# A change to a kernel

A Trainium2 kernel in raw Bass. Each change is traced through the code before it is run; then its result is given, and at the end why.

## The inputs

From the reference program:

~~~python
D_MODEL = 1024
BATCH = 1
SEQ = 1024
DEPTH = 1
DEC_BATCH = 8
DEC_SEQ = 1
PAST_LEN = 8192
PAGE_SIZE = 128
MIX_WIDTH = D_MODEL
SB_WIDTH = MIX_WIDTH // 2
SSM_WIDTH = MIX_WIDTH - SB_WIDTH
SB_HEAD_DIM = 64
SB_HEADS = SB_WIDTH // SB_HEAD_DIM
SB_BIAS_INIT = -8.0
SSM_GROUP = 16
SSM_GROUPS = SSM_WIDTH // SSM_GROUP
SSM_STATE = 64
D_FF = 2816
N_MEM = 256
X_HEADS = 4
X_HEAD_DIM = D_MODEL // X_HEADS
Q_BLOCK = 128
EPS = 1e-6
DT_MIN = 0.001
DT_MAX = 0.1
A_RE_CLIP = -1e-4
kernel_name = 'hymba_stickbreak_s5_macaron_step'
F32 = jnp.float32
~~~

The reference program's inputs, by name, type and shape:

~~~text
x_prompt: float32 [1, 1024, 1024]
x_sample: float32 [8, 1, 1024]
cache_k: float32 [1, 640, 128, 8, 64]
cache_v: float32 [1, 640, 128, 8, 64]
state_ssm_re: float32 [1, 8, 32, 64]
state_ssm_im: float32 [1, 8, 32, 64]
cache_mem_k: float32 [1, 8, 256, 4, 256]
cache_mem_v: float32 [1, 8, 256, 4, 256]
page_table: int32 [8, 64]
mem_prompt: float32 [1, 256, 1024]
g_ffn1: float32 [1, 1024]
w_ffn1_gate: float32 [1, 1024, 2816]
w_ffn1_up: float32 [1, 1024, 2816]
w_ffn1_down: float32 [1, 2816, 1024]
g_mix: float32 [1, 1024]
w_in: float32 [1, 1024, 2048]
sb_bias: float32 [1, 8]
ssm_a_re: float32 [1, 32, 64]
ssm_a_im: float32 [1, 32, 64]
ssm_log_dt: float32 [1, 32]
ssm_b_re: float32 [1, 32, 64, 16]
ssm_b_im: float32 [1, 32, 64, 16]
ssm_c_re: float32 [1, 32, 16, 64]
ssm_c_im: float32 [1, 32, 16, 64]
ssm_d: float32 [1, 512]
w_glu: float32 [1, 512, 512]
b_glu: float32 [1, 512]
g_sb_out: float32 [1, 512]
g_ssm_out: float32 [1, 512]
w_out: float32 [1, 1024, 1024]
g_xattn: float32 [1, 1024]
g_mem: float32 [1, 1024]
w_xq: float32 [1, 1024, 1024]
w_xk: float32 [1, 1024, 1024]
w_xv: float32 [1, 1024, 1024]
w_xo: float32 [1, 1024, 1024]
g_ffn2: float32 [1, 1024]
w_ffn2_gate: float32 [1, 1024, 2816]
w_ffn2_up: float32 [1, 1024, 2816]
w_ffn2_down: float32 [1, 2816, 1024]
g_final: float32 [1024]
~~~

## The kernel

This version passes the check below. Parts that the changes do not touch are left out, as marked.

~~~python
import math
from contextlib import ExitStack
import concourse.bass as bass
from concourse import mybir
from concourse.alu_op_type import AluOpType as ALU
F32 = mybir.dt.float32
F32R = mybir.dt.float32r
I32 = mybir.dt.int32
ACT = mybir.ActivationFunctionType
AX = mybir.AxisListType
ds = bass.ds
P = 128
EPS = 1e-6
KD = 8
NP = 1024
NS = 8
NT = NP + NS
D = 1024
FF = 2816
# ... lines 20 to 26 left out
class Stream:
# ... lines 28 to 32 left out
    def credits_dve(self, dve):
        dve.sem_inc(self.lo_done, RAW_RING)
    def load(self, eng, n, c, src, shape=None):
        eng.wait_ge(self.lo_done, n + 1)
        dst = self.k.raw[:, c % RAW_RING, 0:self.width]
        if shape:
            dst = dst.rearrange("p (k m) -> p k m", k=shape)
        eng.dma_start(dst, src).then_inc(self.landed[c % RAW_RING], 16)
    def hi(self, act, n, c, turn, free=None, used=None):
# ... lines 42 to 44 left out
        act.activation(self.k.whi[c % W_RING][:, 0:self.width], self.k.raw[:, c % RAW_RING, 0:self.width], ACT.Copy).then_inc(self.hi_done, 1)
    def lo(self, dve, n, c):
        dve.wait_ge(self.hi_done, n + 1)
        dve.tensor_tensor(self.k.wlo[c % W_RING][:, 0:self.width], self.k.raw[:, c % RAW_RING, 0:self.width],
                          self.k.whi[c % W_RING][:, 0:self.width].bitcast(F32), ALU.subtract).then_inc(self.lo_done, 1)
    def ready(self, pe, n):
        pe.wait_ge(self.lo_done, n + 1 + RAW_RING)
def each_unit(eng, count, body):
    full = count // 6
    if full > 1:
        with eng.Fori(0, full) as i:
            for c in range(6):
                body(i * 6 + c, c, i * 3 + (c // 2 + 1))
    elif full:
# ... lines 59 to 62 left out
def three_passes(pe, out, whi, wlo, rhi, rlo, first, last):
    pe.matmul(out, whi, rhi, start=first, stop=False)
    pe.matmul(out, whi, rlo, start=False, stop=False)
    return pe.matmul(out, wlo, rhi, start=False, stop=last)
class Norm:
# ... lines 68 to 73 left out
    def act(self, act):
# ... lines 75 to 84 left out
        for t in range(len(self.tiles) + 1):
# ... lines 86 to 98 left out
            elif self.lo is not None:
# ... lines 100 to 108 left out
    def dve(self, v):
# ... lines 110 to 117 left out
        for m in range(total):
            t, k = divmod(m, B)
# ... lines 120 to 143 left out
class Late:
# ... lines 145 to 149 left out
    def at(self, m):
        t, k = divmod(m, KD)
# ... lines 152 to 207 left out
class Project:
    def __init__(self, k, name, count, src, hi, lo, tiles, banks, blocks=KD, late=None):
# ... lines 210 to 213 left out
        self.drained = k.sem(f"{name}_drained")
        assert 6 * len(tiles) % len(banks) == 0 and (count < 12 or count % 6 >= 3)
    def bank(self, c, t):
        return self.banks[(c * len(self.tiles) + t) % len(self.banks)]
    def units(self, eng, body):
# ... lines 219 to 221 left out
        else:
            each_unit(eng, self.count, body)
    def sp(self, sp):
        self.units(sp, lambda n, c, turn: self.w.load(sp, n, c, self.src(n, c, turn - 1), self.blocks))
    def credits_dve(self, v):
        self.w.credits_dve(v)
    def credits_drain(self, eng):
        eng.sem_inc(self.drained, len(self.banks))
    def act(self, act, drain=None, ahead=True):
        T = len(self.tiles)
        def hi(n, c, turn):
            self.w.hi(act, n, c, turn, self.summed, n * T + T)
        def step(n, c, turn):
            self.half = turn - 1
            if drain:
                for t, (t0, size) in enumerate(self.tiles):
                    act.wait_ge(self.summed, n * T + (t + 1 + W_RING * T))
                    drain(n, c, t, t0, size, self.bank(c, t))
# ... lines 240 to 270 left out
    def dve(self, v, drain=None, ahead=True):
        T = len(self.tiles)
        def step(n, c, turn):
            if drain:
                for t, (t0, size) in enumerate(self.tiles):
# ... lines 276 to 278 left out
                    drain(n, c, t, t0, size, self.bank(c, t))
# ... lines 280 to 284 left out
    def pe(self, pe):
        T = len(self.tiles)
        pe.sem_inc(self.summed, W_RING * T)
        def step(n, c, turn):
            self.w.ready(pe, n)
            for t, (t0, size) in enumerate(self.tiles):
                pe.wait_ge(self.drained, n * T + (t + 1))
                for k in range(self.blocks):
                    if self.late and n == 0:
                        self.late.operand(pe, t, k)
                    i = three_passes(pe, self.k.ps[self.bank(c, t)][:, 0:size],
                                     self.k.whi[c % 3][:, k * P:(k + 1) * P], self.k.wlo[c % 3][:, k * P:(k + 1) * P],
                                     self.hi_[:, k, t0:t0 + size], self.lo_[:, k, t0:t0 + size], k == 0,
                                     k == self.blocks - 1)
                i.then_inc(self.summed, 1)
                if self.late and n == 1:
                    self.late.sums(pe, t)
        self.units(pe, step)
class Timetable:
    PER_GROUP = 12
    TICKS = 132
    PERIOD = 15
    CHUNKS = 32
    QUADS = 16
    V_TICKS = 13
    WEIGHED_HERE = 6
# ... lines 311 to 319 stand in the diff
    def quads(self, t):
        b, at = divmod(t - self.VALUES - (self.PERIOD - 1), self.PERIOD)
        if not (0 <= b < self.WEIGHED_HERE and at < self.V_TICKS):
            return range(0)
        return range(b * self.QUADS + at * self.QUADS // self.V_TICKS,
                     b * self.QUADS + (at + 1) * self.QUADS // self.V_TICKS)
    def weighed(self, t, after):
        b = self.sample(t, after)
        return None if b is None or b >= self.WEIGHED_HERE else b
    def quads_before(self, t):
        return sum(len(self.quads(x)) for x in range(t))
class Decode:
    PAGES = 64
    KC = 2
    KR = 4
    VR = 8
    def __init__(self, k, name):
        self.k, a = k, k.a
        self.keys = a["cache_k"].rearrange("g p n -> p g n")
        self.values = a["cache_v"].rearrange("g p n -> p g n")
        self.kt = k.at(f"{name}_kt", [P, self.KR, self.KC * 512])
        self.vt = k.at(f"{name}_vt", [P, self.VR, 512])
        self.q = k.at(f"{name}_q", [P, 512])
# ... lines 343 to 351 left out
        self.pages = k.at(f"{name}_pages", [1, NS * self.PAGES], I32)
# ... lines 353 to 356 left out
        self.v_in = [k.sem(f"{name}_v_in{r}") for r in range(self.VR)]
# ... lines 358 to 367 left out
        self.v_used = k.sem(f"{name}_v_used")
# ... lines 369 to 371 left out
    def load_tables(self, sp):
        sp.dma_start(self.pages[:, :], self.k.a["page_table"].rearrange("b g -> (b g)").rearrange("(a n) -> a n", a=1)).then_inc(self.tables_in, 16)
        sp.dma_start(self.bias[:, :], self.k.a["sb_bias"].rearrange("(a n) -> a n", a=1).to_broadcast([P, NS])).then_inc(self.tables_in, 16)
        sp.wait_ge(self.tables_in, 32)
    def load_k(self, sp, n):
        b, c = divmod(n, 32)
# ... lines 378 to 383 left out
        for j in range(self.KC):
            at = b * self.PAGES + c * self.KC + j
            page = sp.value_load(self.pages[0:1, at:at + 1], min_val=0, max_val=639)
            sp.dma_start(self.kt[:, n % self.KR, j * 512:(j + 1) * 512], self.keys[:, ds(page, 1), :]).then_inc(self.k_in[n % self.KR], 16)
# ... lines 388 to 403 left out
    def load_v(self, pool, n):
        if n >= self.VR:
            pool.wait_ge(self.v_used, n // 4 - self.VR // 4 + 1)
        page = pool.value_load(self.pages[0:1, n:n + 1], min_val=0, max_val=639)
        pool.dma_start(self.vt[:, n % self.VR], self.values[:, ds(page, 1), :]).then_inc(self.v_in[n % self.VR], 16)
    def score(self, v, n):
        b, c = divmod(n, 32)
# ... lines 411 to 440 left out
        last = 8 * (self.PAGES - 1)
# ... lines 442 to 452 left out
    def own_heads(self, v, b):
        v.wait_ge(self.v_used, (b + 1) * 16)
# ... lines 455 to 468 left out
    def weights(self, act, b):
# ... lines 470 to 473 left out
        elif b:
            act.wait_ge(self.v_used, b * 16)
# ... lines 476 to 493 left out
    def weigh(self, pe, n):
        b, quad = divmod(n, 16)
        if quad == 0:
# ... lines 497 to 499 left out
        for c in range(4):
            p = n * 4 + c
            pe.wait_ge(self.v_in[p % self.VR], (p // self.VR + 1) * 16)
            i = pe.matmul(self.k.ps[6][32 * c:32 * c + 32, :], self.w[:, quad * 32:(quad + 1) * 32], self.vt[:, p % self.VR],
                          start=quad == 0, stop=quad == 15)
        i.then_inc(self.v_used, 1)
# ... lines 506 to 511 left out
class Values:
    VR = 8
    FIRST = Timetable.WEIGHED_HERE
    COUNT = NS - FIRST
    BANKS = (6, 7)
    def __init__(self, k, vt, w, own, mask, pages):
        self.k, self.vt, self.w, self.own, self.mask, self.pages = k, vt, w, own, mask, pages
        self.values = k.a["cache_v"].rearrange("g p n -> p g n")
        self.pages_in, self.weights_in, self.consts, self.v_used, self.own_done, self.columns_done, self.stored = (
            k.sem(f"late_v_{s}") for s in ("pages_in", "weights_in", "consts", "used", "own_done", "columns", "stored"))
        self.v_in = [k.sem(f"late_v_in{r}") for r in range(self.VR)]
    def load_pages(self, sp):
        sp.dma_start(self.pages[:, :], self.k.a["page_table"][self.FIRST:NS].rearrange("b g -> (b g)").rearrange("(a n) -> a n", a=1)).then_inc(self.pages_in, 16)
    def load_weights(self, sp):
        sp.wait_ge(self.k.weights_kept, 16 * self.COUNT)
        for b in range(self.COUNT):
            sp.dma_start(self.w[:, b], self.k.ws_dram[b]).then_inc(self.weights_in, 16)
    def prepare(self, pool):
        pool.memset(self.mask[:, :], 1.0).then_inc(self.consts, 1)
        for c in range(4):
            rows = self.mask[32 * c:32 * c + 32, :]
            pool.wait_ge(self.consts, 1 + 2 * c)
            pool.affine_select(out=rows, in_=rows, compare_op=ALU.is_ge, fill=0.0, base=512 * c,
                               pattern=[[1, 512]], channel_multiplier=-64).then_inc(self.consts, 1)
            pool.wait_ge(self.consts, 2 + 2 * c)
# ... lines 537 to 547 stand in the diff
            pe.wait_ge(self.weights_in, 16 * self.COUNT)
        for c in range(4):
            p = n * 4 + c
            pe.wait_ge(self.v_in[p % self.VR], (p // self.VR + 1) * 16)
            i = pe.matmul(self.k.ps[self.BANKS[b]][32 * c:32 * c + 32, :], self.w[:, b, quad * 32:(quad + 1) * 32],
                          self.vt[:, p % self.VR], start=quad == 0, stop=quad == 15)
        i.then_inc(self.v_used, 1)
    def own_heads(self, v, b):
        v.wait_ge(self.consts, 9)
        v.wait_ge(self.v_used, (b + 1) * 16)
        v.tensor_tensor(self.own[:, b], self.k.ps[self.BANKS[b]], self.mask[:, :], ALU.mult).then_inc(self.own_done, 1)
    def columns(self, pe, b):
        pe.wait_ge(self.own_done, b + 1)
        for j in range(4):
            i = pe.matmul(self.k.ps[self.BANKS[b]][:, j:j + 1], self.own[:, b, j * P:(j + 1) * P], self.k.ones[:, 0:1],
                          start=True, stop=True)
        i.then_inc(self.columns_done, 1)
    def store(self, act, b):
        act.wait_ge(self.columns_done, b + 1)
        act.activation(self.k.osT[:, :, self.FIRST + b:self.FIRST + b + 1],
                       self.k.ps[self.BANKS[b]][:, 0:4].rearrange("p (k a) -> p k a", a=1), ACT.Copy).then_inc(self.stored, 1)
class Kernel:
    def __init__(self, nc, a, o):
# ... lines 571 to 576 left out
    def at(self, name, shape, dt=F32):
# ... lines 578 to 583 left out
    def persistent(self):
# ... lines 585 to 588 left out
        self.whi = [self.at(f"whi{s}", [P, D], F32R) for s in range(W_RING)]
# ... lines 590 to 597 left out
        self.ps = [self.psum[:, b * 512:(b + 1) * 512] for b in range(8)]
# ... lines 599 to 611 left out
    def samples_ahead(self):
        nc, a, o, ps, place = self.nc, self.a, self.o, self.ps, self.place
        CH, RING, NFF, FB = 256, 5, FF // 256, FF // P
        T, L, C, G = 16, 8, 16, 32
# ... lines 616 to 667 left out
        order = [("rows", 0)]
# ... lines 669 to 676 left out
        at = {item: n for n, item in enumerate(order)}
        bank_of = lambda item: ps[5 + at[item] % 2]
        groups_of = lambda i: slice(i // 2 * 8 + i % 2, i // 2 * 8 + 8, 2)
        names = ("consts", "x_in", "rows_in", "dt_in", "b_in", "c_in", "d_in", "used", "x_ps", "x_sb", "squared", "sums", "rooted",
                 "inverse", "h", "acc_sb", "pre_ps", "silu", "g", "turned", "taken", "v", "act", "kg_added", "delta", "moved",
# ... lines 682 to 690 left out
        with nc.Block() as block:
# ... lines 692 to 746 left out
            def _(act):
# ... lines 748 to 768 left out
                def silu(c):
                    act.wait_ge(q["pre_ps"], c + 1)
                    act.activation(sg[:, c], small(c)[:, 0:2 * NS], ACT.Silu)
                    act.activation(up[:, c], small(c)[:, 2 * NS:4 * NS], ACT.Copy).then_inc(q["silu"], 1)
# ... lines 773 to 795 left out
                for c in range(NFF):
# ... lines 797 to 800 left out
                    if c:
                        silu(c - 1)
# ... lines 803 to 811 left out
                silu(NFF - 1)
# ... lines 813 to 816 left out
                def hi(m):
                    t, k = divmod(m, KD)
# ... lines 819 to 843 left out
            def _(v):
# ... lines 845 to 985 left out
                v.wait_ge(q["silu"], NFF)
# ... lines 987 to 1033 left out
            def _(pe):
# ... lines 1035 to 1052 left out
                def pre(c):
                    pe.wait_ge(q["acc_sb"], c + 1)
                    if c >= 2:
                        pe.wait_ge(q["silu"], c - 1)
# ... lines 1057 to 1137 left out
                def out_rows(b):
# ... lines 1139 to 1141 left out
                    elif b >= 2:
                        pe.wait_ge(q["rows_sb"], b - 1)
                    mm(ps[5 + b % 2][0:NS, :], sel[:, :], ac[:, b], start=True, stop=True).then_inc(q["rows_ps"], 1)
                for c in range(8):
                    n = IN0 + c
                    if c == 4:
                        pe.wait_ge(q["p_scaled"], 2 * KD)
                    pe.wait_ge(landed[n % RING], 16 * (n // RING + 1))
                    for k in range(KD):
                        r = 32 * (k % 4)
                        i = mm(ps[BANKS_IN[c // 2]][r:r + 32, c % 2 * CH:(c % 2 + 1) * CH], hT[:, 1, k], wide_view(n)[:, k], start=k < 4, stop=k >= 4)
                    i.then_inc(q["used"], 1)
                    if c % 2 and c > 1:
                        out_rows(c // 2 - 1)
                out_rows(3)
    def ffn1(self):
        nc, a, ps = self.nc, self.a, self.ps
        self.cursor = self.arena
        name, tiles, gate, up, down = "ffn", PROMPT_TILES, a["w_ffn1_gate"], a["w_ffn1_up"], a["w_ffn1_down"]
        T, N, GROUPS, DOWNS, DR = 2, NP, FF // 256, 2 * KD, 2
        plan = Timetable()
        hhi, hlo = self.hhi, self.hlo
        self.cursor += 2 * 4 * KD * N
        ghi = self.at(f"{name}_ghi", [P, 2, N], F32R)
# ... lines 1166 to 1172 stand in the diff
        up_ps = self.sem(f"{name}_up_ps")
        silu = self.sem(f"{name}_silu")
        g_done = self.sem(f"{name}_g_done")
        g_hi = self.sem(f"{name}_g_hi")
        g_lo = self.sem(f"{name}_g_lo")
        down_ps = self.sem(f"{name}_down_ps")
        drained = self.sem(f"{name}_drained")
        def weight_unit(n):
            i, c = divmod(n, 6)
            if c < 4:
                return (gate, up)[c % 2].rearrange("(k p) n -> p k n", p=P)[:, :, i * 256 + c // 2 * P:i * 256 + (c // 2 + 1) * P], 8
            return down.rearrange("(b p) n -> p b n", p=P)[:, i * 2 + c - 4:i * 2 + c - 3, :], 1
        def split_in(t):
            i, at = divmod(t, plan.PER_GROUP)
            if at == 0:
                return [i * 6 + 1, i * 6 + 2] if i else [2]
            n = {2: 3, 4: 4, 6: 5, 8: 6}.get(at)
            return [] if n is None or i * 6 + n >= GROUPS * 6 else [i * 6 + n]
        ticks = range(plan.TICKS)
        with nc.Block() as block:
            @block.sync
            def _(sp):
                def load(n):
                    if n < GROUPS * 6:
                        src, parts = weight_unit(n)
                        w.load(sp, n, n % 6, src, parts)
                d.load_tables(sp)
                for n in range(4):
                    load(n)
                for n in range(d.KR):
                    d.load_k(sp, n)
                for t in ticks:
                    for n in split_in(t):
                        load(n + RAW_RING)
                    for n in plan.chunks(t):
                        if n + d.KR < NS * plan.CHUNKS:
                            d.load_k(sp, n + d.KR)
            @block.gpsimd
            def _(pool):
                d.prepare(pool)
                begun = 0
                for t in ticks:
                    until = min(4 * plan.quads_before(t) + d.VR, plan.WEIGHED_HERE * d.PAGES)
                    for n in range(begun, until if t >= plan.PERIOD + 2 else 0):
# ... lines 1217 to 1219 left out
            def _(act):
                act.sem_inc(silu, T)
# ... lines 1222 to 1226 left out
                def silu_tile(i, f, t):
                    act.wait_ge(gate_ps, i * (2 * T) + (f * T + t + 1))
                    act.wait_ge(g_done, i * (2 * T) + (f * T + t + 1))
                    act.activation(sg[:, t], ps[GATE[t]], ACT.Silu).then_inc(silu, 1)
                def g_hi_tile(i, f, t):
                    act.wait_ge(g_done, i * (2 * T) + (f * T + t + 1 + T))
                    act.wait_ge(down_ps, i * DOWNS + 1)
# ... lines 1234 to 1241 left out
                for t in ticks:
                    i, at = divmod(t, plan.PER_GROUP)
                    base = i * (2 * T)
                    if at == 0:
                        if i:
                            hi(i * 6 + 1, down_ps, i * DOWNS + 1)
                        hi(i * 6 + 2, down_ps, i * DOWNS + 1)
                    elif at == 1:
                        silu_tile(i, 0, 0)
                    elif at == 2:
                        silu_tile(i, 0, 1)
                        hi(i * 6 + 3, gate_ps, base + T)
                    elif at == 3:
                        g_hi_tile(i, 0, 0)
                    elif at == 4:
                        g_hi_tile(i, 0, 1)
                        hi(i * 6 + 4, up_ps, base + T)
                    elif at == 5:
                        silu_tile(i, 1, 0)
                    elif at == 6:
                        silu_tile(i, 1, 1)
                        hi(i * 6 + 5, gate_ps, base + 2 * T)
                    elif at == 7:
                        g_hi_tile(i, 1, 0)
                    elif at == 8:
                        hi(i * 6 + 6, up_ps, base + 2 * T)
                        g_hi_tile(i, 1, 1)
                    beside(t)
                for t in range(plan.TICKS, plan.TICKS + plan.PERIOD):
                    beside(t)
                act.wait_ge(self.weights_kept, 16 * (NS - plan.WEIGHED_HERE))
            @block.vector
            def _(v):
# ... lines 1275 to 1281 stand in the diff
                    v.wait_ge(up_ps, i * (2 * T) + (f * T + t + 1))
                    v.wait_ge(silu, i * (2 * T) + (f * T + t + 1 + T))
                    v.wait_ge(g_lo, i * (2 * T) + (f * T + t + 1))
                    v.tensor_tensor(gt[:, t], sg[:, t], ps[UP[t]], ALU.mult).then_inc(g_done, 1)
                def g_lo_tile(i, f, t):
                    v.wait_ge(g_hi, i * (2 * T) + (f * T + t + 1))
                    part = slice(t * 512, (t + 1) * 512)
                    v.tensor_tensor(glo[:, f, part], gt[:, t], ghi[:, f, part].bitcast(F32), ALU.subtract).then_inc(g_lo, 1)
                def beside(t):
                    if (b := plan.sample(t, plan.SOFT)) is not None:
                        d.softplus(v, b)
                    if (b := plan.sample(t, plan.LATER)) is not None:
                        d.later_pages(v, b)
                    if (b := plan.sample(t, plan.LOGW)) is not None:
                        d.log_weights(v, b)
                    if (b := plan.weighed(t, plan.OWN)) is not None:
                        d.own_heads(v, b)
                def drain(i, m):
# ... lines 1300 to 1306 stand in the diff
                    chunks = iter(plan.chunks(t))
                    tiles_down = iter(range(4 * (at - 8), 4 * (at - 7)) if at >= 8 else ())
                    def drain_next():
                        m = next(tiles_down, None)
                        if m is not None:
                            drain(i, m)
                    def score_next():
                        n = next(chunks, None)
                        if n is not None:
                            d.score(v, n)
                            drain_next()
                            d.score_heads(v, n)
                            drain_next()
                    if at in (3, 4):
                        g_tile(i, 0, at - 3)
                    elif at in (7, 8):
                        g_tile(i, 1, at - 7)
                    for n in split_in(t):
                        w.lo(v, n, n % 6)
                    beside(t)
                    score_next()
                    if at in (4, 5):
                        g_lo_tile(i, 0, at - 4)
                    elif at in (7, 8):
                        g_lo_tile(i, 1, at - 7)
                    score_next()
                    score_next()
                    for m in tiles_down:
                        drain(i, m)
                    if (b := plan.sample(t, 0)) is not None:
                        d.add_bias(v, b)
                for t in range(plan.TICKS, plan.TICKS + plan.PERIOD):
                    beside(t)
            @block.tensor
            def _(pe):
                pe.sem_inc(down_ps, 1)
                def unit_tile(i, c, t):
                    f, is_up = divmod(c, 2)
                    if t == 0:
# ... lines 1346 to 1351 stand in the diff
                                            hlo[:, k, t * 512:(t + 1) * 512], k == 0, k == KD - 1)
                    last.then_inc(up_ps if is_up else gate_ps, 1)
                def down_tile(i, m):
                    t, k = divmod(m, KD)
                    if m == 0:
                        w.ready(pe, i * 6 + 4)
# ... lines 1358 to 1366 stand in the diff
                def beside(t):
                    for n in plan.quads(t):
                        d.weigh(pe, n)
                    if (b := plan.weighed(t, plan.COLUMNS)) is not None:
                        d.columns(pe, b)
                    if (b := plan.sample(t, plan.SUMS)) is not None:
                        d.page_sums(pe, b)
                    if (b := plan.sample(t, plan.TRI)) is not None:
                        d.within_page(pe, b)
                for t in ticks:
                    i, at = divmod(t, plan.PER_GROUP)
                    if at < 8:
                        unit_tile(i, at // 2, at % 2)
                    else:
                        for m in range(4 * (at - 8), 4 * (at - 7)):
                            down_tile(i, m)
                    beside(t)
                for t in range(plan.TICKS, plan.TICKS + plan.PERIOD):
                    beside(t)
    def ffn(self, name, tiles, gate, up, down, gain):
        nc, a, ps = self.nc, self.a, self.ps
        self.cursor = self.arena
        T = len(tiles)
        N = tiles[-1][0] + tiles[-1][1]
        GROUPS = FF // 256
# ... lines 1392 to 1399 left out
        DR = 2
        GATE = list(range(T))
        UP = list(range(T, 2 * T))
        DOWN = [2 * T, 2 * T + 1]
# ... lines 1404 to 1409 left out
        late = Late(self, f"{name}_n", tiles, lambda k, t0, n: self.xT[:, k, t0:t0 + n],
                    lambda k: self.gains[:, gain, k:k + 1], hhi, hlo, square, acc, root, mean, DOWN)
# ... lines 1412 to 1415 left out
        silu = self.sem(f"{name}_silu")
        g_done = self.sem(f"{name}_g_done")
# ... lines 1418 to 1420 left out
        drained = self.sem(f"{name}_drained")
        added = self.sem(f"{name}_added")
        def gate_unit(wt, i, f):
            return wt.rearrange("(k p) n -> p k n", p=P)[:, :, ds(i * 256 + f * P, P)]
        def down_unit(i, f):
            return down.rearrange("(b p) n -> p b n", p=P)[:, ds(i * 2 + f, 1), :]
        def groups(eng, body):
            body(0, False)
            with eng.Fori(1, GROUPS - 1) as i:
                body(i, False)
            body(GROUPS - 1, True)
        with nc.Block() as block:
            @block.sync
            def _(sp):
                def body(i, last):
                    def unit(c, j, e):
                        if j is None or isinstance(j, int) and j > GROUPS - 1:
                            return
                        if c < 4:
                            w.load(sp, j * 6 + c, c, gate_unit((gate, up)[c % 2], j, c // 2), 8)
                        else:
                            w.load(sp, j * 6 + c, c, down_unit(j, c - 4), 1)
# ... lines 1443 to 1447 left out
                for c in range(4):
                    w.load(sp, c, c, gate_unit((gate, up)[c % 2], 0, c // 2), 8)
                groups(sp, body)
            @block.gpsimd
            def _(pool):
                pool.sem_inc(added, DR)
                def body(i, last):
                    for m in range(TILES_DOWN):
                        t, k = divmod(m, KD)
                        t0, n = tiles[t]
                        x = self.xT[:, k, t0:t0 + n]
                        pool.wait_ge(drained, i * TILES_DOWN + (m + 3))
                        pool.tensor_tensor(x, x, dt_[:, m % DR, 0:n], ALU.add).then_inc(added, 1)
                groups(pool, body)
            @block.scalar
            def _(act):
                act.sem_inc(silu, T)
                act.sem_inc(drained, 2)
# ... lines 1466 to 1474 left out
                def silus(i, f):
                    for t, (t0, n) in enumerate(tiles):
                        act.wait_ge(gate_r, i * (2 * T) + (f * T + t + 1 + T))
                        act.wait_ge(g_done, i * (2 * T) + (f * T + t + 1))
                        act.activation(sg[:, t, 0:n], gr[:, t, 0:n], ACT.Silu).then_inc(silu, 1)
                def g_his(i, f):
                    for t, (t0, n) in enumerate(tiles):
                        act.wait_ge(g_done, i * (2 * T) + (f * T + t + 1 + T))
                        act.wait_ge(down_ps, i * TILES_DOWN + 1)
                        act.activation(ghi[:, f, t0:t0 + n], gt[:, t, 0:n], ACT.Copy).then_inc(g_hi, 1)
                def body(i, last):
# ... lines 1486 to 1496 left out
                    for m in range(TILES_DOWN):
# ... lines 1498 to 1500 left out
                        act.activation(dt_[:, m % DR, 0:n], ps[DOWN[m % 2]][:, 0:n], ACT.Copy,
                                       scale=0.5).then_inc(drained, 1)
# ... lines 1503 to 1506 left out
            def _(v):
                w.credits_dve(v)
                v.sem_inc(g_done, T)
                v.sem_inc(g_lo, T)
                v.sem_inc(gate_r, T)
                v.sem_inc(up_r, T)
# ... lines 1513 to 1519 left out
                def gates(i, f):
                    for t, (t0, n) in enumerate(tiles):
# ... lines 1522 to 1524 left out
                        v.wait_ge(silu, i * (2 * T) + (f * T + t + 1))
                        v.tensor_tensor(gr[:, t, 0:n], ps[GATE[t]][:, 0:n], late.inverse_rms(t), ALU.mult).then_inc(gate_r, 1)
                def gs(i, f):
                    for t, (t0, n) in enumerate(tiles):
                        v.wait_ge(up_ps, i * (2 * T) + (f * T + t + 1))
                        v.wait_ge(g_lo, i * (2 * T) + (f * T + t + 1))
                        v.tensor_tensor(gt[:, t, 0:n], ps[UP[t]][:, 0:n], late.inverse_rms(t), ALU.mult).then_inc(up_r, 1)
                    for t, (t0, n) in enumerate(tiles):
                        v.wait_ge(silu, i * (2 * T) + (f * T + t + 1 + T))
                        v.wait_ge(up_r, i * (2 * T) + (f * T + t + 1 + T))
                        v.tensor_tensor(gt[:, t, 0:n], gt[:, t, 0:n], sg[:, t, 0:n], ALU.mult).then_inc(g_done, 1)
# ... lines 1536 to 1554 left out
            def _(pe):
                pe.sem_inc(down_ps, 1)
                def unit(i, c):
                    f, is_up = divmod(c, 2)
                    w.ready(pe, i * 6 + c)
                    for t, (t0, n) in enumerate(tiles):
                        pe.wait_ge(up_r if is_up else gate_r, i * (2 * T) + (f * T + t + 1))
                        bank = (UP if is_up else GATE)[t]
                        for k in range(KD):
                            if isinstance(i, int) and i == 0 and c == 0:
                                late.operand(pe, t, k)
                            last = three_passes(pe, ps[bank][:, 0:n], self.whi[c % 3][:, k * P:(k + 1) * P],
# ... lines 1567 to 1571 left out
                def body(i, last):
# ... lines 1573 to 1576 left out
                    for m in range(TILES_DOWN):
                        t, k = divmod(m, KD)
# ... lines 1579 to 1581 left out
                        pe.wait_ge(drained, i * TILES_DOWN + (m + 1))
                        for f in range(2):
                            j = three_passes(pe, ps[DOWN[m % 2]][:, 0:n], self.whi[1 + f][:, k * P:(k + 1) * P],
# ... lines 1585 to 1588 left out
    def project_in(self):
# ... lines 1590 to 1600 left out
        proj = Project(self, "in", 16, lambda n, c, half: a["w_in"].rearrange("(k p) n -> p k n", p=P)[:, :, ds(n * P, P)],
                       hhi, hlo, PROMPT_TILES, [0, 1, 2, 3, 4, 5], late=late)
        with nc.Block() as block:
# ... lines 1604 to 1610 left out
            def _(v):
                proj.credits_dve(v)
                proj.credits_drain(v)
                def drain(n, c, t, t0, size, bank):
                    v.tensor_tensor(self.qkvu[:, n, t0:t0 + size], self.ps[bank][:, 0:size], late.inverse_rms(t),
                                    ALU.mult).then_inc(proj.drained, 1)
# ... lines 1617 to 1620 left out
    def attention(self):
        nc, a, o, ps = self.nc, self.a, self.o, self.ps
# ... lines 1623 to 1640 left out
        S = {n: self.sem(f"at_{n}") for n in names}
# ... lines 1642 to 1658 left out
        with nc.Block() as block:
# ... lines 1660 to 1749 left out
            def _(pe):
# ... lines 1751 to 1766 left out
                def turn(item):
                    n = number[item]
                    if n >= 2:
                        before = items[n - 2]
                        if before[0] == "rows":
                            pe.wait_ge(S["v_rows" if before[2] else "k_rows"], before[1] * 2 + before[3] + 1)
                        else:
                            pe.wait_ge(S["taken"], sum(x[0] == "turn" for x in items[:n - 1]))
# ... lines 1775 to 1787 left out
                def values(s):
# ... lines 1789 to 1793 left out
                    pe.wait_ge(S["taken"], sum(x[0] == "turn" for x in items[:number[of_step(s)[-1]] + 1]))
# ... lines 1795 to 1802 left out
                for i in range(STEPS + 3):
# ... lines 1804 to 1812 left out
                    if i >= 3:
                        values(i - 3)
    def ssm(self):
        nc, a, o, ps = self.nc, self.a, self.o, self.ps
        T, L, C, G = 16, 8, 16, 32
# ... lines 1818 to 1835 left out
        S = [place("s_S0", [P, T, SW], 33), place("s_S1", [P, T, SW], 21, ring=True)]
# ... lines 1837 to 1842 left out
        late_v = Values(self, place("s_vt", [P, Values.VR, 512], 99), place("s_vw", [P, Values.COUNT, 512], 41.25),
                        place("s_vown", [P, Values.COUNT, 512], 56), place("s_vmask", [P, 512], 29.25, ring=True),
                        place("s_vpages", [1, Values.COUNT * 64], 80.125, I32))
        glu = Project(self, "glu", 4, lambda n, c, half: a["w_glu"].rearrange("(k p) n -> p k n", p=P)[:, :, n * P:(n + 1) * P],
                      ghi, glo, ALL_TILES, [0, 1, 2, 3, 4, 5], blocks=4)
        names = ("gm_in", "rot_in", "ck_in", "smalls_in", "u_in", "toep_in", "cleared", "quad", "taken", "v", "ystores", "split_hi",
                 "split_lo", "gated")
        q = {n: self.sem(f"s_{n}") for n in names}
        groups_of = lambda i: slice(i // 2 * 8 + i % 2, i // 2 * 8 + 8, 2)
        quads, kinds = 0, {}
        for kind, n in (("U", 8), ("X", 11), ("gsum", 16), ("final", 1), ("y", 8), ("ysample", 8), ("turn", 9)):
            kinds[kind] = quads
            quads += n
        with nc.Block() as block:
            @block.sync
            def _(sp):
                late_v.load_pages(sp)
                sp.wait_ge(q["cleared"], 1)
                sp.dma_start(Us[0:NS, :, 0], self.us_dram.rearrange("b (g c) -> b g c", c=C)).then_inc(q["u_in"], 16)
                sp.dma_start(Us[32:32 + NS, :, L - 1], self.us_dram.rearrange("b (g c) -> b g c", c=C)).then_inc(q["u_in"], 16)
                for i in range(2):
                    sp.dma_start(gm[i][:, :, :].rearrange("p t n -> p (t n)"), self.gm_dram[i]).then_inc(q["gm_in"], 16)
                for i in range(2):
                    sp.dma_start(rot[i][:, :, :].rearrange("p t n -> p (t n)"), self.rot_dram[i]).then_inc(q["rot_in"], 16)
                sp.dma_start(smalls[:, :], self.smalls_dram).then_inc(q["smalls_in"], 16)
                for i in range(2):
                    sp.dma_start(ck[i][:, :, :, :].rearrange("p t k c -> p (t k c)"), self.ck_dram[i]).then_inc(q["ck_in"], 16)
                sp.wait_ge(q["cleared"], 2)
                taps = self.kg_dram.rearrange("c (g n) -> c g n", g=G)
                for l in range(L):
# ... lines 1873 to 1878 stand in the diff
                for j, dst in enumerate(("ssm_re_sample", "ssm_im_sample")):
                    sp.dma_start(o[dst].rearrange("b (t x) -> (b t) x", x=P), srows[:, 2 + j]).then_inc(q["ystores"], 16)
                sp.wait_ge(q["taken"], kinds["turn"])
                glu.sp(sp)
                sp.wait_ge(q["ystores"], 64)
            @block.gpsimd
            def _(pool):
                pool.memset(Us[:, :, :], 0.0).then_inc(q["cleared"], 1)
# ... lines 1887 to 1894 stand in the diff
                def take(kind, i, out, in_, func=ACT.Copy, last=True, **kw):
                    act.wait_ge(q["quad"], kinds[kind] + i + 1)
                    ins = act.activation(out, in_, func, **kw)
                    if last:
                        ins.then_inc(q["taken"], 1)
                def bank(kind, i):
                    return ps[(kinds[kind] + i) % 4]
                for i in range(8):
                    take("U", i, U[:, :, i], bank("U", i).rearrange("p (g c) -> p g c", c=C))
                for i in range(11):
                    n = min(3, G - 3 * i)
                    take("X", i, X[:, 3 * i:3 * i + n].rearrange("p g n -> p (g n)"), bank("X", i)[:, 0:n * XW])
                for i in range(16):
                    b = bank("gsum", i)[:, 0:2 * XW].rearrange("p (i n) -> p i n", i=2)
                    for j in range(2):
                        take("gsum", i, S[j][:, i, 1:SW], b[:, j, 0:P], last=False)
                    take("gsum", i, gsm[:, :, i], b[:, :, XW - NS:XW])
                take("final", 0, srows[0:T, 0:2].rearrange("p i x -> p (i x)"), bank("final", 0)[0:T, 0:2 * P], last=False)
                take("final", 0, srows[:, 2:4].rearrange("p i x -> p (i x)"), bank("final", 0)[:, 2 * P:4 * P])
                for i in range(8):
                    take("y", i, yg[:, :, :].rearrange("p l (g c) -> p g l c", c=C)[:, groups_of(i)],
                         bank("y", i).rearrange("p (g l c) -> p g l c", g=4, l=L), ACT.Gelu_apprx_tanh)
                for i in range(8):
                    take("ysample", i, ys[:, :].rearrange("p (g c) -> p g c", c=C)[:, groups_of(i)],
                         bank("ysample", i)[0:NS].rearrange("p (g n) -> p g n", g=4)[:, :, 0:C], ACT.Gelu_apprx_tanh)
                for b in range(Values.COUNT):
                    late_v.store(act, b)
                for i in range(8):
                    take("turn", i, gT[:, :, i:NP:L], bank("turn", i).rearrange("p (k n) -> p k n", k=4))
                take("turn", 8, gT[:, :, NP:NT], bank("turn", 8)[:, 0:4 * NS].rearrange("p (k n) -> p k n", k=4))
                act.wait_ge(q["taken"], kinds["turn"] + 9)
# ... lines 1926 to 1928 left out
                def gate(n, c, tt, t0, size, bank_):
# ... lines 1930 to 1932 left out
                    act.activation(sig[:, m % 2, 0:size], ps[bank_][:, 0:size], ACT.Sigmoid,
                                   bias=self.b_glu[:, n:n + 1]).then_inc(glu.drained, 1)
                glu.act(act, gate, ahead=False)
            @block.vector
            def _(v):
# ... lines 1938 to 1960 left out
                v.wait_ge(q["taken"], kinds["gsum"] + 16)
# ... lines 1962 to 1986 left out
                for b in range(Values.COUNT):
                    late_v.own_heads(v, b)
# ... lines 1989 to 1991 left out
                def gated(n, c, tt_, t0, size, bank_):
                    m = n * 3 + tt_
                    v.wait_ge(glu.drained, 6 + m + 1)
# ... lines 1995 to 1998 left out
            def _(pe):
                def quad(kind, i):
                    n = kinds[kind] + i
# ... lines 2002 to 2004 left out
                def done(ins):
                    ins.then_inc(q["quad"], 1)
                mm, turn = pe.matmul, pe.transpose
                for l in range(8):
                    b = quad("U", l)
# ... lines 2010 to 2012 left out
                pe.wait_ge(q["taken"], kinds["X"])
                pe.wait_ge(q["u_in"], 32)
                for i in range(11):
                    b = quad("X", i)
# ... lines 2017 to 2021 left out
                pe.wait_ge(q["taken"], kinds["gsum"])
                pe.wait_ge(q["gm_in"], 32)
                for t_ in range(T):
                    b = quad("gsum", t_)
# ... lines 2026 to 2029 left out
                quads_of_values = iter(range(Values.COUNT * 16))
                def weigh(count):
                    for _ in range(count):
                        n = next(quads_of_values, None)
                        if n is not None:
                            late_v.weigh(pe, n)
                weigh(14)
                pe.wait_ge(q["v"], self.ssm_states)
                b = quad("final", 0)
# ... lines 2039 to 2045 left out
                for kind in ("y", "ysample"):
                    for i in range(8):
                        b = quad(kind, i)
# ... lines 2049 to 2064 left out
                for b in range(Values.COUNT):
                    late_v.columns(pe, b)
                pe.wait_ge(q["taken"], kinds["turn"])
                for l in range(8):
                    b = quad("turn", l)
# ... lines 2070 to 2072 left out
                b = quad("turn", 8)
# ... lines 2074 to 2076 left out
                pe.wait_ge(q["taken"], kinds["turn"] + 9)
# ... lines 2078 to 2086 left out
    def memory(self):
        nc, a, o, ps = self.nc, self.a, self.o, self.ps
# ... lines 2089 to 2103 left out
        proj = Project(self, "m", 16, lambda n, c, half: view(("w_xk", "w_xv")[c % 2])[:, :, ds(half * P, P)],
# ... lines 2105 to 2107 left out
        with nc.Block() as block:
# ... lines 2109 to 2117 left out
            def _(act):
# ... lines 2119 to 2125 left out
                def drain(n, c, t, t0, size, bank):
                    dst = (self.mkT, mvT)[c % 2]
                    act.activation(dst[:, ds(proj.half, 1), :], ps[bank][:, 0:size].rearrange("p (a n) -> p a n", a=1),
                                   ACT.Copy).then_inc(proj.drained, 1)
# ... lines 2130 to 2141 left out
            def _(pe):
# ... lines 2143 to 2152 left out
                pe.wait_ge(proj.drained, 16 + 3)
# ... lines 2154 to 2161 left out
    def add_product(self, name, weight, hi, lo, norm=None, before=None):
        nc, a = self.nc, self.a
        proj = Project(self, name, KD, lambda n, c, half: a[weight].rearrange("(k p) n -> p k n", p=P)[:, :, ds(n * P, P)],
                       hi, lo, ALL_TILES, [0, 1, 2, 3, 4, 5])
        with nc.Block() as block:
# ... lines 2167 to 2170 left out
            def _(act):
                proj.act_ahead(act)
                if before:
                    before(act)
# ... lines 2175 to 2178 left out
            def _(v):
# ... lines 2180 to 2184 left out
                def add(n, c, t, t0, size, bank):
                    x = self.xT[:, ds(n, 1), t0:t0 + size]
                    v.tensor_tensor(x, x, self.ps[bank][:, 0:size].rearrange("p (a n) -> p a n", a=1), ALU.add).then_inc(proj.drained, 1)
# ... lines 2188 to 2210 left out
    def cross_queries(self):
# ... lines 2212 to 2221 left out
        proj = Project(self, "xq", KD, lambda n, c, half: a["w_xq"].rearrange("(k p) n -> p k n", p=P)[:, :, ds(n * P, P)],
                       self.xhi, self.xlo, ALL_TILES, [0, 1, 2, 3, 4, 5], late=late)
        with nc.Block() as block:
# ... lines 2225 to 2231 left out
            def _(v):
                proj.credits_dve(v)
                proj.credits_drain(v)
                def drain(n, c, t, t0, size, bank):
                    v.tensor_tensor(self.qT[:, n, t0:t0 + size], self.ps[bank][:, 0:size], late.inverse_rms(t),
                                    ALU.mult).then_inc(proj.drained, 1)
# ... lines 2238 to 2241 left out
    def cross(self):
        nc, a, ps, place = self.nc, self.a, self.ps, self.place
# ... lines 2244 to 2258 left out
        names = ("q_ps", "q_rows", "q_stored", "sc_ps", "maxed", "exped", "scaled", "turned", "pT", "pv", "o_hi", "o_lo",
                 "product", "reduced", "v_used", "consts", "s_ps", "s_dve", "s_exp", "s_turned", "padded", "all_v", "kept",
# ... lines 2261 to 2264 left out
        with nc.Block() as block:
            @block.sync
            def _(sp):
                def load(n):
                    if n >= 4:
                        if n - 4 < NS:
                            sp.wait_ge(q["reduced"], n - 3)
                        else:
                            sp.wait_ge(q["v_used"], n - 4 - NS + 1)
                    src = a["cache_mem_k" if n < NS else "cache_mem_v"][n % NS].rearrange("(b p) n -> p b n", p=P)
                    sp.dma_start(cache[:, n % 4], src).then_inc(cache_in[n % 4], 16)
                for n in range(4):
                    load(n)
# ... lines 2278 to 2280 left out
                for n in range(2 * NS):
# ... lines 2282 to 2285 left out
                    if n + 4 < 2 * NS:
                        load(n + 4)
# ... lines 2288 to 2305 left out
            def _(act):
# ... lines 2307 to 2309 left out
                for i in range(GR + 2):
# ... lines 2311 to 2324 left out
                    if i >= 2:
                        h, half = divmod(i - 2, 2)
# ... lines 2327 to 2335 left out
            def _(v):
                v.tensor_reduce(sel[:, :], self.ident[0:32, 0:32].rearrange("p (h b) -> p b h", b=NS), AX.X, ALU.add).then_inc(q["kept"], 1)
                for i in range(GR + 2):
# ... lines 2339 to 2353 left out
                    if i >= 2:
                        h, half = divmod(i - 2, 2)
# ... lines 2356 to 2377 left out
            def _(pe):
# ... lines 2379 to 2381 left out
                for i in range(GR + 2):
                    if i < GR:
                        h, half = divmod(i, 2)
# ... lines 2385 to 2419 left out
                for b in range(NS):
# ... lines 2421 to 2426 left out
                    ins.then_inc(q["all_v"] if b == NS - 1 else q["v_used"], 1)
# ... lines 2428 to 2432 left out
        nc, o, ps, place = self.nc, self.o, self.ps, self.place
# ... lines 2434 to 2524 left out
~~~

## The check

Each version is built for the chip and then run in the instruction-level simulator with its race detector on. The run must end, and the outputs must be finite and agree with the reference within bounds. A version can fail by a data race, a semaphore race, a deadlock, NaN or inf, wrong values, a read of memory that it has not written, or a refusal by the build. The simulator fills memory that was never written with NaN and refuses most reads of bytes that still belong to an earlier tile.

## Change 1, to the kernel above

~~~diff
--- before.py
+++ after.py
@@ -311,9 +311,14 @@
     KEEP, SOFT, SUMS, LATER, TRI, LOGW, WEIGH, VALUES = range(1, 9)
     OWN = COLUMNS = VALUES + V_TICKS
     STORE = OWN + 1
+    ROOM = (19, 29, 24, 27, 19, 27, 24, 24, 8, 18, 18, 18)
     def chunks(self, t):
-        span = NS * self.PERIOD
-        return range(min(t, span) * NS * self.CHUNKS // span, min(t + 1, span) * NS * self.CHUNKS // span)
+        b, at = divmod(t, self.PERIOD)
+        if b >= NS:
+            return range(0)
+        room = [self.ROOM[(b * self.PERIOD + x) % self.PER_GROUP] for x in range(self.PERIOD)]
+        return range(b * self.CHUNKS + self.CHUNKS * sum(room[:at]) // sum(room),
+                     b * self.CHUNKS + self.CHUNKS * sum(room[:at + 1]) // sum(room))
     def sample(self, t, after):
         b, rest = divmod(t - after + 1, self.PERIOD)
         return b - 1 if rest == 0 and 1 <= b <= NS else None
@@ -537,11 +542,12 @@
             pool.affine_select(out=rows, in_=rows, compare_op=ALU.is_ge, fill=0.0, base=63 - 512 * c,
                                pattern=[[-1, 512]], channel_multiplier=64).then_inc(self.consts, 1)
         pool.wait_ge(self.pages_in, 16)
-    def load(self, pool, n):
-        if n >= self.VR:
-            pool.wait_ge(self.v_used, n // 4 - self.VR // 4 + 1)
-        page = pool.value_load(self.pages[0:1, n:n + 1], min_val=0, max_val=639)
-        pool.dma_start(self.vt[:, n % self.VR], self.values[:, ds(page, 1), :]).then_inc(self.v_in[n % self.VR], 16)
+    def load(self, eng, parity):
+        for n in range(parity, self.COUNT * 64, 2):
+            if n >= self.VR:
+                eng.wait_ge(self.v_used, n // 4 - self.VR // 4 + 1)
+            page = eng.value_load(self.pages[0:1, n:n + 1], min_val=0, max_val=639)
+            eng.dma_start(self.vt[:, n % self.VR], self.values[:, ds(page, 1), :]).then_inc(self.v_in[n % self.VR], 16)
     def weigh(self, pe, n):
         b, quad = divmod(n, 16)
         if n == 0:
@@ -1166,7 +1172,9 @@
         glo = self.at(f"{name}_glo", [P, 2, N], F32R)
         sg = self.at(f"{name}_silu", [P, T, 512])
         gt = self.at(f"{name}_g", [P, T, 512])
-        GATE, UP, DOWN = (0, 1), (2, 3), (4, 5)
+        GATE, UP = (0, 1), (2, 3)
+        DOWN = (4, 5, 0, 1, 2, 3, 4, 5, 0, 1, 2, 3, 4, 5, 2, 3)
+        last_down = lambda bank: max(m for m in range(DOWNS) if DOWN[m] == bank)
         d = Decode(self, name)
         w = Stream(self, name)
         gate_ps = self.sem(f"{name}_gate_ps")
@@ -1275,7 +1283,6 @@
                 w.credits_dve(v)
                 v.sem_inc(g_done, T)
                 v.sem_inc(g_lo, T)
-                v.sem_inc(drained, DR)
                 w.lo(v, 0, 0)
                 w.lo(v, 1, 1)
                 def g_tile(i, f, t):
@@ -1300,7 +1307,7 @@
                     tile, k = divmod(m, KD)
                     x = self.xT[:, k, tile * 512:(tile + 1) * 512]
                     v.wait_ge(down_ps, i * DOWNS + (m + 2))
-                    v.scalar_tensor_tensor(out=x, in0=ps[DOWN[m % DR]], scalar=0.5, in1=x, op0=ALU.mult,
+                    v.scalar_tensor_tensor(out=x, in0=ps[DOWN[m]], scalar=0.5, in1=x, op0=ALU.mult,
                                            op1=ALU.add).then_inc(drained, 1)
                 for t in ticks:
                     i, at = divmod(t, plan.PER_GROUP)
@@ -1346,6 +1353,8 @@
                         w.ready(pe, i * 6 + c)
                     pe.wait_ge(g_done if is_up else silu, i * (2 * T) + (f * T + t + 1))
                     bank = (UP if is_up else GATE)[t]
+                    if f == 0 and i:
+                        pe.wait_ge(drained, (i - 1) * DOWNS + last_down(bank) + 1)
                     for k in range(KD):
                         last = three_passes(pe, ps[bank], self.whi[c % 3][:, k * P:(k + 1) * P],
                                             self.wlo[c % 3][:, k * P:(k + 1) * P], hhi[:, k, t * 512:(t + 1) * 512],
@@ -1358,9 +1367,17 @@
                         w.ready(pe, i * 6 + 5)
                     if k == 0:
                         pe.wait_ge(g_lo, i * (2 * T) + (2 * T + t + 1))
-                    pe.wait_ge(drained, i * DOWNS + (m + 1))
+                    before = [x for x in range(m) if DOWN[x] == DOWN[m]]
+                    if before:
+                        pe.wait_ge(drained, i * DOWNS + before[-1] + 1)
+                    elif DOWN[m] in GATE:
+                        pe.wait_ge(silu, i * (2 * T) + (T + DOWN[m] - GATE[0] + 1 + T))
+                    elif DOWN[m] in UP:
+                        pe.wait_ge(g_done, i * (2 * T) + (T + DOWN[m] - UP[0] + 1 + T))
+                    elif i:
+                        pe.wait_ge(drained, (i - 1) * DOWNS + last_down(DOWN[m]) + 1)
                     for f in range(2):
-                        j = three_passes(pe, ps[DOWN[m % 2]], self.whi[1 + f][:, k * P:(k + 1) * P],
+                        j = three_passes(pe, ps[DOWN[m]], self.whi[1 + f][:, k * P:(k + 1) * P],
                                          self.wlo[1 + f][:, k * P:(k + 1) * P], ghi[:, f, t * 512:(t + 1) * 512],
                                          glo[:, f, t * 512:(t + 1) * 512], f == 0, f == 1)
                     j.then_inc(down_ps, 1)
@@ -1873,6 +1890,10 @@
                     sp.dma_start(toep[l * C:(l + 1) * C, :, l * C:P], taps[:, :, 0:(L - l) * C]).then_inc(q["toep_in"], 16)
                 sp.wait_ge(q["quad"], kinds["gsum"])
                 late_v.load_weights(sp)
+                sp.wait_ge(late_v.pages_in, 16)
+                sp.wait_ge(q["gm_in"], 32)
+                sp.wait_ge(q["quad"], kinds["final"])
+                late_v.load(sp, 1)
                 sp.wait_ge(q["taken"], kinds["final"] + 1)
                 for j, dst in enumerate(("ssm_re_prompt", "ssm_im_prompt")):
                     sp.dma_start(o[dst].rearrange("g p -> (g p)").rearrange("(r x) -> r x", x=P), srows[0:T, j]).then_inc(q["ystores"], 16)
@@ -1887,8 +1908,7 @@
                 pool.memset(toep[:, :, :], 0.0).then_inc(q["cleared"], 1)
                 late_v.prepare(pool)
                 pool.wait_ge(q["quad"], kinds["final"])
-                for n in range(Values.COUNT * 64):
-                    late_v.load(pool, n)
+                late_v.load(pool, 0)
             @block.scalar
             def _(act):
                 glu.credits_drain(act)
~~~

### Trace

1. Hunks in order.
- `Timetable.chunks`: key chunks per tick now follow `ROOM`, per sample of 15 ticks. Touches `d.load_k` on sync and `d.score` on vector.
- `Values.load(eng, parity)`: loops over pages of one parity. Touches `vt` slots, `v_in`, `v_used`, `pages`.
- `DOWN` becomes 16 banks indexed by m; `last_down` is new.
- `v.sem_inc(drained, DR)` removed.
- `drain` reads `ps[DOWN[m]]`.
- `unit_tile` gains a `drained` wait for f == 0, i > 0.
- `down_tile` gets four kinds of wait, and writes `ps[DOWN[m]]`.
- `ssm` sync: three waits and `late_v.load(sp, 1)`.
- `ssm` gpsimd: `late_v.load(pool, 0)`.

2. Chunks: coverage. For a sample b the range runs from `b * 32` at at=0 to `b * 32 + 32` at at=14, and neighbouring ticks share the bound, so 0..255 is covered once. t ≥ 120 gives `range(0)`. `add_bias` uses `sample(t, 0)`, that is t = 15b+14, after that tick's chunks, so the sample is complete there.

3. Chunks: the vector loop calls `score_next()` three times; a fourth chunk in a tick would be lost. Sum of `ROOM` is 255. Windows: b=0 adds 19+29+24, 327; b=1 starts at phase 3, adds 27+19+27, 328; b=2 starts at 6, adds 24+24+8, 311; b=3 starts at 9, adds 54, 309; b=4..7 repeat. The largest room is 29: 29·32/311 = 2.98, at most 3. For b=3 the quotient is 3.003, so a 4 is conceivable. By hand: rooms 18, 18, 18, 19, 29; sums 73 and 102; 32·73/309 = 7.56 → 7, 32·102/309 = 10.56 → 10; three chunks. The next room, 24, gives at most 3. No chunk is dropped.

4. Does the prefetch still fit? `load_k(sp, n + d.KR)` runs at chunk n's tick with KR = 4, so chunk n's load is issued on the tick of chunk n−4, at latest the same tick but after an earlier score. Sync in a tick first issues `load(n + RAW_RING)`, which waits for `lo_done` of unit n; vector does `w.lo` before `score_next()`. No circle. The inner lines of `load_k` (378–383) are left out; a once-per-sample action could sit at c == 0, loaded when chunk 28 is scored. That chunk falls in at=13 for the old formula and also for the new: b=0 has 26 chunks before at=13 and 29 before 14; b=1 27 and 29; b=2 28 and 31; b=3 28 and 30. The distance to the sample's end is unchanged.

5. Down banks. DOWN: m0→4, 1→5, 2→0, 3→1, 4→2, 5→3, 6→4, 7→5, 8→0, 9→1, 10→2, 11→3, 12→4, 13→5, 14→2, 15→3. `last_down`: bank 0→8, 1→9, 2→14, 3→15, 4→12, 5→13. Vector drains in m order (four per tick at 8..11), so `drained` = i·16+m+1 after tile m, the credit being gone.

6. Tensor writes bank 0 at m=2 while scalar may still read the gate? `elif DOWN[m] in GATE` waits `silu` ≥ 4i + (2+0+1+2) = 4i+5. With scalar's credit of T=2 that is 4i+3 silus: f=0 two tiles, then f=1, t=0. That is bank 0's last reader. m=3: 4i+6, f=1, t=1. m=4, bank 2: `g_done` ≥ 4i+5, same credit, so `g_tile(i,1,0)` is done, the reader of `ps[UP[0]]`. m=5: 4i+6. All four readers are covered.

7. Reuse within a group: m=6 waits 16i+1 (m0 drained), m=8 16i+3 (m2), m=10 16i+5 (m4), m=12 has before = [0, 6], 16i+7, m=14 has [4, 10], 16i+11, m=15 16i+12. Each value names exactly the bank's last drain.

8. Across groups: m=0 for i>0 waits 16(i−1)+13, tile 12 drained, and m=1 waits 14. For i=0 banks 4 and 5 have no earlier tile in this block. Gate units, f=0, i>0: bank 0 waits 16(i−1)+9, bank 1 +10; up: bank 2 +15, bank 3 +16. For f=1 the bank was last written by f=0 of the same group, and the old `silu`/`g_done` wait covers its reader. So a bank shared by tensor and vector is never touched at once, which the Trainium skill's PSUM page says the chip raises as an error rather than arbitrates.

9. Are the matmul flags right? `three_passes(..., f == 0, f == 1)` opens with start on a whole 512-column bank; the skill says that start clears the bank's written bits, and the preceding group in that bank has been read. The gate starts at k == 0 likewise. Two open gate, up or down groups never share a bank.

10. Deadlock among ticks. Vector at 8: `g_tile(i,1,1)`, scores with drains m0, m1, then `g_lo_tile(i,1,1)`. Drain m0 needs `down_ps` of m0, which needs `g_lo` ≥ 4i+5 with credit 2, meaning `g_lo_tile(i,1,0)`, done in tick 7. m=2 and 3 need silus of ticks 5 and 6; m=5 needs tick 8's first vector instruction. Tiles 8..15 need the `g_lo` tile of the end of tick 8, and tensor reaches them at tick 10. Tensor at the next group's at=0 needs drain 8 (tick 10), and at=2 needs drain 14 (tick 11). All lie behind. For the last group, i=10, drains 0..15 finish in tick 131.

11. Any wait left relying on the removed credit? The printed `drained` waits in `ffn1` are all rewritten. Scalar's lines 1222–1226 and 1234–1241 are left out; nothing printed waits there on it. `DOWN[m % DR]` no longer appears.

12. Values.load. COUNT = 2, so 128 pages. Pool takes 0, 2, ..., 126, slots 0, 2, 4, 6; sync takes the odd ones. Each `v_in[r]` has increments from one queue only. n=8: waits `v_used` ≥ 1, quad 0 (pages 0..3) consumed; n=9 same; n=12: 2; n=127: 31−2+1 = 30. Page n+8 is thus issued after tensor waited for page n's full 16, so no wait counts a mixture from two DMAs. The matmul's increment releases the slot, tensor's matmuls completing in order.

13. Sync's first read and write. `value_load` reads `pages`, and `sp.wait_ge(late_v.pages_in, 16)` comes first. The write to `vt` is behind `q["quad"] ≥ kinds["final"]`, the condition Pool uses, plus `gm_in` 32, sync's own earlier DMAs. Region neighbours of `s_vt` are partly left out; the count orders the tensor readers for any waiter, sync as well as Pool. A register-offset DMA from sync is the form `load_k` already has, and it neither casts nor accumulates.

14. Does sync stall something? It now holds the four state stores and `glu.sp` until 30 quads are weighed. Tensor's first `weigh(14)` follows gsum and needs odd pages; sync's wait on quad `final` is met by gsum's 16, before `weigh`. `load_weights` precedes on sync and waits only on `weights_kept`. Sync's other loads that tensor needs, itself or through vector, ahead of `glu` (rot, ck, toep, smalls) were issued before. The stores wait on `taken` final+1 and feed only `ystores`, waited for by sync at its end and by scalar ahead of its `glu` part; `glu.sp` waits for `taken` turn. Parts of tensor and scalar in that block are left out; no printed line waits for a later sync action.

15. Weighing. Bank hand-offs, slot hand-offs and the chunk count all close by number. The riskiest new access is tensor's down tile m=2 into bank 0, closed by `pe.wait_ge(silu, i * (2 * T) + (T + DOWN[m] - GATE[0] + 1 + T))`; next is sync's odd `vt` slots, closed by the `v_used` wait. Remaining doubt lies in left-out lines. The forecast is that the version will pass.

Verdict before the run: it passes the check (chance of passing: 88 in 100).

### Result

The version passed the check. It also gave the right result on a Trainium2 chip.

## Why change 1 passed

A near version failed with a data race:

~~~text
RaceCondition: Single-core race (core 0)
WRITE(s_vt_25516) without proper synchronization with prior op WRITE(s_gm0_25495) that updates s_gm_in to 16, but this WRITE only waited on s_gm_in >= 0 since its last clear or decrement (282 increments before that are not counted). Both are SDMA packets (numbered per (queue, engine) ring, over the whole run, in the order their producers registered them): prior is packets on HWDGE queue of SP (qSPDynamicHW) engines 0,1,2,3,4,5,6,7,8,9,10,11,12,13,14,15 (#670 on engine 0); current is packets on HWDGE queue of SP (qSPDynamicHW) engines 0,1,2,3,4,5,6,7,8,9,10,11,12,13,14,15 (#687 on engine 0): sa [cut]
[cut]
~~~

From that version to this one:

~~~diff
--- before.py
+++ after.py
@@ -1892,4 +1892,6 @@
                 late_v.load_weights(sp)
                 sp.wait_ge(late_v.pages_in, 16)
+                sp.wait_ge(q["gm_in"], 32)
+                sp.wait_ge(q["quad"], kinds["final"])
                 late_v.load(sp, 1)
                 sp.wait_ge(q["taken"], kinds["final"] + 1)
~~~

The easiest place to break was sync's first odd pages. For n = 1, 3, 5, 7 the test `if n >= self.VR` skips the `v_used` wait, so those writes into `vt` depend only on waits ahead of `late_v.load(sp, 1)`.

The message shows that `s_vt` reuses bytes of `s_gm0`, which sync itself loads earlier. The near version had only `late_v.pages_in` there, and before it `quad` ≥ `kinds["gsum"]` = 8 + 11 = 19. Tensor waits for `gm_in` ≥ 32 only after that count, so nothing ordered the load of `s_gm0` before the page write: "only waited on s_gm_in >= 0". Both are SP queue packets. The Trainium skill's DMA page says that one queue does not order DMA writes; the completion semaphore does.

`sp.wait_ge(q["gm_in"], 32)` waits for both gm loads. `sp.wait_ge(q["quad"], kinds["final"])`, 35, also waits for all 16 gsum quads, likely gm's readers (their matmul lines are left out). Pool's half needs no `gm_in` wait of its own: its `quad` ≥ 35 comes after tensor's `gm_in` wait. Which of the two added lines alone would suffice was not run.

In `ffn1`, every reuse of a bank by `DOWN` names its last reader's count.

The trace in hindsight. The forecast was right. Step 13 decided it: it names both waits ahead of sync's first write, though not the overlap with `s_gm0`, which only the message shows. Step 15 is false where it says "sync's odd `vt` slots, closed by the `v_used` wait": pages 1, 3, 5 and 7 skip that wait, and `gm_in` ≥ 32 with `quad` ≥ 35 close them. The recounted chunk sums (327, 328, 311, 309), `drained` values and `silu` values stand. Steps 4, 11, 13 and 14 leaned in part on left-out lines (`load_k`, scalar's `ffn1` lines, placements, parts of `ssm`); the check and the chip run found no fault through them.

To carry over. When part of a load loop moves to another DMA queue, list what the old issuer had waited for before the first trips that skip the ring wait, and check that the new issuer waits for the completion of earlier DMAs into the reused bytes, its own included.
